# A change to a kernel

A Trainium2 kernel in raw Bass. Each change is traced through the code before it is run; then its result is given, and at the end why.

## The inputs

From the reference program:

~~~python
D_MODEL = 1024
BATCH = 1
SEQ = 256
DEPTH = 1
DEC_BATCH = 8
DEC_SEQ = 1
PAST_LEN = 2048
PAGE_SIZE = 128
N_HEADS = 8
HEAD_DIM = 64
ATTN_WIDTH = N_HEADS * HEAD_DIM
CONV_CH = D_MODEL // 2
CONV_WIDTH = 31
MOBA_BLOCK = 256
MOBA_TOPK = 3
Q_CHUNK = 16
D_FF = ((8 * D_MODEL // 3 + 255) // 256) * 256
EPS = 1e-6
NEG = -1e30
kernel_name = 'moba_conformer_hybrid_step'
_drawn_inputs = setup_inputs
def setup_inputs(seed: int = 0) -> dict:
    key = jax.random.key(seed)
    ks = jax.random.split(key, 24)
    f32 = jnp.float32
    n_pages = PAST_LEN // PAGE_SIZE
    n_used = DEC_BATCH * n_pages
    n_phys = n_used + max(1, n_used // 4)
    nrm = lambda k, shape, s: jax.random.normal(k, shape, f32) * s
    page_table = jax.random.permutation(ks[0], n_phys)[:n_used].reshape(DEC_BATCH, n_pages).astype(jnp.int32)
    w_in_cols = 3 * ATTN_WIDTH + 2 * CONV_CH + 2 * D_MODEL
    return {
        'x_prompt': nrm(ks[1], (BATCH, SEQ, D_MODEL), 1.0),
        'x_sample': nrm(ks[2], (DEC_BATCH, DEC_SEQ, D_MODEL), 1.0),
        'cache_k': nrm(ks[3], (n_phys, PAGE_SIZE, N_HEADS, HEAD_DIM), 1.0),
        'cache_v': nrm(ks[4], (n_phys, PAGE_SIZE, N_HEADS, HEAD_DIM), 1.0),
        'state_conv': nrm(ks[5], (DEC_BATCH, CONV_WIDTH - 1, CONV_CH), 0.5),
        'page_table': page_table,
        'c_prompt': nrm(ks[6], (BATCH, D_MODEL), 1.0),
        'c_sample': nrm(ks[7], (DEC_BATCH, D_MODEL), 1.0),
        'w_ada': nrm(ks[8], (D_MODEL, 6 * D_MODEL), 0.5 * D_MODEL ** -0.5),
        'b_ada': nrm(ks[9], (6 * D_MODEL,), 0.01),
        'g_norm1': 1.0 + nrm(ks[10], (D_MODEL,), 0.02),
        'w_in': nrm(ks[11], (D_MODEL, w_in_cols), D_MODEL ** -0.5),
        'g_q': 1.0 + nrm(ks[12], (HEAD_DIM,), 0.02),
        'g_k': 1.0 + nrm(ks[13], (HEAD_DIM,), 0.02),
        'w_attn_proj': nrm(ks[14], (ATTN_WIDTH, D_MODEL), ATTN_WIDTH ** -0.5),
        'w_dwconv': nrm(ks[15], (CONV_WIDTH, 1, CONV_CH), CONV_WIDTH ** -0.5),
        'b_dwconv': nrm(ks[16], (CONV_CH,), 0.01),
        'g_conv_ln': 1.0 + nrm(ks[17], (CONV_CH,), 0.02),
        'b_conv_ln': nrm(ks[18], (CONV_CH,), 0.01),
        'w_conv_proj': nrm(ks[19], (CONV_CH, D_MODEL), CONV_CH ** -0.5),
        'w_out': nrm(ks[20], (D_MODEL, D_MODEL), D_MODEL ** -0.5),
        'g_norm2': 1.0 + nrm(ks[21], (D_MODEL,), 0.02),
        'w_ffn_in': nrm(ks[22], (D_MODEL, 2 * D_FF), D_MODEL ** -0.5),
        'w_ffn_out': nrm(ks[23], (D_FF, D_MODEL), D_FF ** -0.5),
    }
def setup_inputs(seed=0):
    import zlib
    import numpy as np
    out = dict(_drawn_inputs(seed))
    spreads = {}
    factors = {'b_ada': 2.866,
     'g_norm1': 2.821,
     'g_q': 18.507,
     'g_k': 7.813,
     'b_dwconv': 8.0,
     'g_conv_ln': 23.495,
     'b_conv_ln': 48.583,
     'g_norm2': 8.0}
    for name, (base, spread) in spreads.items():
        noise = np.random.default_rng([zlib.crc32(name.encode()), seed]).standard_normal(out[name].shape)
        drawn = base * np.exp(spread * noise) if base else spread * noise
        out[name] = __import__('jax').numpy.asarray(drawn.astype(out[name].dtype))
    for name, factor in factors.items():
        out[name] = (out[name] * factor).astype(out[name].dtype)
    return out
~~~

## The kernel

This version passes the check below. Parts that the changes do not touch are left out, as marked.

~~~python
from contextlib import ExitStack
import concourse.bass as bass
from concourse import mybir
F32 = mybir.dt.float32
F32R = mybir.dt.float32r
I32 = mybir.dt.int32
U32 = mybir.dt.uint32
ALU = mybir.AluOpType
ACT = mybir.ActivationFunctionType
AX = mybir.AxisListType
P = 128
D = 1024
KD = D // P
S = 256
B = 8
# ... lines 16 to 36 left out
FAR = 1e33
SLOT = 4096
RING = 3
K_RING = 3
V_ADA, V_G1, V_G2, V_BDW, V_GLN, V_BLN, V_GQ, V_GK, V_ROWS = 0, 48, 56, 64, 68, 72, 76, 77, 78
# ... lines 42 to 48 stand in the diff
         + [(f"o{t}", f"out{t // 4}", t % 4, 0, KD) for t in range(8)]
         + [(f"f{4 * n + e}", f"fin{n}", (0, 2, 1, 3)[e], 0, KD) for n in range(FT // 2) for e in range(4)]
         + [(f"y{t}", f"fout{t}", 0, k, min(k + 8, FT)) for t in range(KD) for k in range(0, FT, 8)])
UNIT_RING = 4
AHEAD = UNIT_RING - 1
FIRST_OUT, FIRST_FFN = 2 * KD, 3 * KD
LAST_UNIT = {slot: u for u, (_, slot, _, _, _) in enumerate(UNITS)}
ADA_AFTER = {3: 4, 9: 5, 13: 6, FIRST_OUT + 1: 7, FIRST_OUT + 3: 8, FIRST_OUT + 5: 9}
ADT_AFTER = {5: 4, 11: 5, 15: 6, FIRST_OUT + 2: 7, FIRST_OUT + 4: 8, FIRST_OUT + 6: 9, FIRST_FFN + 5: 10, FIRST_FFN + 9: 11}
TOGETHER = 3
PLACE = dict(zip(SLOTS, [0, 1, 2, 0, 1, 2, 0, 1] + [n % 2 for n in range(B - 1)]))
PLACE.update(conv=2, attn=1, mod4=0, mod5=0, out0=3, mod6=2, out1=4, mod7=0, mod8=2, mod9=0, mod10=3, mod11=4)
PLACE.update({name: (1, 2, 0)[n % 3] for n, name in enumerate(x for x in SLOTS if x[0] == "f")})
BEFORE = {name: next((x for x in reversed(SLOTS[:n]) if PLACE[x] == PLACE[name]), None) for n, name in enumerate(SLOTS)}
LOADS = {name: sum(1 for x in SLOTS[:n + 1] if PLACE[x] == PLACE[name]) for n, name in enumerate(SLOTS)}
FILLS = (["c"] + [f"x{t}" for t in range(8)] + ["vec", "st0", "st1", "adt"]
         + [f"{x}{t}" for x in "qkv" for t in range(4)] + ["a0", "b0", "vn0", "vn1", "vs", "ks", "kn0", "kn1", "so", "a1", "b1"])
for _b in range(B - 1):
    FILLS.append(f"g{FIRST_GATE[_b]}")
    if _b == B - 2:
        FILLS += ["ct", "lnm"]
    FILLS.append(f"g{FIRST_GATE[_b] + 1}")
    FILLS.append(THIRD.get(_b, "lnv"))
# ... lines 72 to 83 stand in the diff
NUMBER = {name: n for n, name in enumerate(FILLS)}
SPLITS = ([("q", t, f"q{t}") for t in range(1, 4)] + [(x, t, f"{x}{t}") for x in "kv" for t in range(4)]
          + [("glu", 0, "a0"), ("glu", 2, "b0"), ("glu", 1, "a1"), ("glu", 3, "b1")])
SPLIT = {name: n for n, (_, _, name) in enumerate(SPLITS)}
ON_POOL = tuple(name for _, _, name in SPLITS if name != "q2")
ON_DVE = tuple(name for _, _, name in SPLITS if name not in ON_POOL)
# ... lines 90 to 96 stand in the diff
CONV_LOOPS = 6
CONV_PART = CT * (TAPS - 1) // CONV_LOOPS
CONV_SPLIT = (6, 6, 8)
def program(nc, x_prompt, x_sample, cache_k, cache_v, state_conv, page_table, c_prompt, c_sample,
            w_ada, b_ada, g_norm1, w_in, g_q, g_k, w_attn_proj, w_dwconv, b_dwconv,
            g_conv_ln, b_conv_ln, w_conv_proj, w_out, g_norm2, w_ffn_in, w_ffn_out,
            y_prompt, y_sample, k_prompt, v_prompt, conv_prompt, k_sample, v_sample, conv_sample):
    with ExitStack() as ctx:
# ... lines 105 to 110 left out
        def sem(name):
            return ctx.enter_context(nc.semaphore(name))
# ... lines 113 to 123 left out
        ident = sb("ident", [P, P])
# ... lines 125 to 136 left out
        vec = vt[:, 0:V_ROWS]
        taps = vt[:, V_ROWS:].rearrange("p (t c) -> p t c", c=CT)
        modT = sb("modT", [P, 48, B + 1])
        cT = sb("cT", [P, KD, 32])
# ... lines 141 to 147 left out
        mrow = sb("mrow", [P, 2, P])
# ... lines 149 to 152 left out
        cmp1, cmp2 = (mrow[0:H, 0, 64 * e:64 * e + 64].rearrange("p (m n) -> p m n", m=NB) for e in range(2))
# ... lines 154 to 227 left out
        qbc = [pb("qbc0"), pb("qbc1")]
        chain = pb("chain")
        psS = pb("psS")
        psT = pb("psT")
# ... lines 232 to 237 stand in the diff
        spread_max, spread_sum = small[:, 0:H], small[:, 16:16 + H]
        pv, pvT, ownT = chain, psT[:, 384:392], small[:, 256:256 + AT * B]
        vec_in, x_in, c_in, st_in, pt_in = sem("vec_in"), sem("x_in"), sem("c_in"), sem("st_in"), sem("pt_in")
        w_full = [sem(f"w_full{n}") for n in range(RING + 2)]
        k_full = [sem(f"k_full{n}") for n in range(K_RING)]
# ... lines 243 to 248 stand in the diff
        pool_step = sem("pool_step")
        acc_full = sem("acc_full")
        acc_free = [sem("acc_free0"), sem("acc_free1")]
        dve_step = sem("dve_step")
# ... lines 253 to 270 left out
        ps_ready, pb_ready, pe_ready, pn_ready = sem("ps_ready"), sem("pb_ready"), sem("pe_ready"), sem("pn_ready")
# ... lines 272 to 282 left out
        def bank_of(name):
            return qbc[int(name[1]) - 2] if name in ("f2", "f3") else acc[NUMBER[name] % 2]
        def when_full(eng, name):
            eng.wait_ge(acc_full, NUMBER[name] + 1)
            return bank_of(name)
        def freed(ins, name):
            return ins.then_inc(acc_free[NUMBER[name] % 2], 1)
        def wait_freed(eng, name):
            eng.wait_ge(acc_free[NUMBER[name] % 2], NUMBER[name] // 2 + 1)
# ... lines 292 to 294 left out
        def unit(u):
            _, slot, t, k0, k1 = UNITS[u]
            n, kn = PLACE[slot], FT if slot[:4] == "fout" else 4 if slot in ("conv", "attn") else KD
# ... lines 298 to 300 left out
        def unit_place_free(eng, u):
            if u >= UNIT_RING:
# ... lines 303 to 306 left out
                else:
                    eng.wait_ge(acc_full, NUMBER[name] + 1)
# ... lines 309 to 320 left out
        def _(sp):
            def load(name):
                dst = slot_at(name)
                before = BEFORE[name]
                if name == "conv":
                    sp.wait_ge(k_used, STEPS // CH * (CH * B - 1))
                if name == "mod4":
                    sp.wait_ge(v_full[CH - 1], 16 * B)
                if name == "out0":
                    sp.wait_ge(v_used, CH * B)
                if name == "out1":
                    sp.wait_ge(pp_ready, B)
                    sp.wait_ge(ownt_ready, 1)
                if before is not None:
                    if before[:3] == "ada":
# ... lines 336 to 341 stand in the diff
                kind, num = name.rstrip("0123456789"), int(name[len(name.rstrip("0123456789")):] or 0)
                def cols(w, c0, n_):
                    return w[:, c0:c0 + n_].rearrange("(k p) n -> p k n", p=P)
                glu0 = 3 * A
                if kind == "ada":
                    parts = [(dst.rearrange("p (k n) -> p k n", k=2),
                              w_ada[2 * P * num:2 * P * num + 2 * P, 0:2 * D].rearrange("(k p) n -> p k n", p=P))]
                elif kind == "mod":
                    parts = [(full, cols(w_ada, 512 * num, 512))]
                elif kind in ("q", "k", "v"):
                    parts = [(full, cols(w_in, A * "qkv".index(kind), A))]
                elif kind == "glu":
                    parts = [(full[:, :, 0:2 * P], cols(w_in, glu0, 2 * P)),
                             (full[:, :, 2 * P:4 * P], cols(w_in, glu0 + C, 2 * P))]
                elif kind == "mix":
                    wide = P * (3 if THIRD.get(num, "")[:1] == "g" else 2)
                    parts = [(full[:, :, 0:wide], cols(w_in, glu0 + 2 * C + P * FIRST_GATE[num], wide))]
                    if num < 4:
                        parts.append((full[:, :, 2 * P:3 * P], cols(w_in, glu0 + C * (num % 2) + P * (num // 2 + 2), P)))
                elif kind in ("conv", "attn"):
                    w = w_conv_proj if kind == "conv" else w_attn_proj
                    parts = [(dst.rearrange("p (k n) -> p k n", k=4), w.rearrange("(k p) n -> p k n", p=P))]
                elif kind == "out":
                    parts = [(full, cols(w_out, 512 * num, 512))]
                elif kind == "fin":
# ... lines 367 to 374 left out
                for d, s in parts:
                    sp.dma_start(d, s).then_inc(w_full[PLACE[name]], 16)
            load(SLOTS[0])
            for t in range(2):
                sp.dma_start(xn[:, t, :], x_prompt[0, t * P:(t + 1) * P, :]).then_inc(x_in, 16)
            sp.dma_start(xn[0:B, 2, :], x_sample[:, 0, :]).then_inc(x_in, 16)
            sp.dma_start(ptable[:, :], page_table.rearrange("(o b) p -> o (b p)", o=1).to_broadcast([P, B * PG]))\
# ... lines 382 to 384 left out
            for e in range(2):
                for t in range(3):
                    wait_freed(sp, f"y{t}{e}")
                    half = slice(512 * e, 512 * e + 512)
                    dst = y_prompt[0, t * P:(t + 1) * P, half] if t < 2 else y_sample[:, 0, half]
                    sp.dma_start(dst, yn[0:dst.shape[0], t, half]).then_inc(stored, 16)
            sp.wait_ge(stored, 16 * 15)
        @block.gpsimd
        def _(pool):
# ... lines 394 to 399 left out
            step(g.memset(ident[:, :], 0.0))
            g.affine_select(out=ident[:, :], in_=ident[:, :], compare_op=ALU.not_equal, fill=1.0,
# ... lines 402 to 482 left out
            def add_taps(b, part):
                for i in conv_part(b, part):
# ... lines 485 to 488 left out
                    g.tensor_tensor(cvT[:, t, 0:S], cvT[:, t, 0:S], cprod[:, i % CONV_RING, :], ALU.add)\
                        .then_inc(conv_added, 1)
            pool.wait_ge(rows_ready, 1)
            pool.wait_ge(acc_full, NUMBER["vec"] + 1)
# ... lines 493 to 497 left out
            for name in ON_POOL:
# ... lines 499 to 503 left out
                if name == "v0":
                    pool.wait_ge(acc_full, NUMBER[LAST_FILL["k"]] + 1)
# ... lines 506 to 512 left out
            for b in range(B):
                add_taps(b, 0)
                if b == 0:
                    pool.wait_ge(acc_full, NUMBER["b1"] + 1)
# ... lines 517 to 525 left out
        def _(act):
            def func(out, in_, f, **kw):
                return nc.scalar.activation(out, in_, f, **kw)
            act.dma_start(cn[0:1, :], c_prompt).then_inc(c_in, 16)
            act.dma_start(cn[1:B + 1, :], c_sample).then_inc(c_in, 16)
            act.wait_ge(c_in, 32)
            func(cn, cn, ACT.Silu).then_inc(c_silu, 1)
            act.wait_ge(consts, 2)
            bank = when_full(act, "c")
# ... lines 535 to 543 stand in the diff
            for t in range(3):
                rows = slice(0, P if t < 2 else B)
                func(squares[t][rows, :], xn[rows, t, :], ACT.Square, accum_out=rowsq[rows, t:t + 1]).then_inc(row_sq, 1)
            act.wait_ge(row_sq, 3)
            func(rowfac, rowsq, ACT.Sqrt, scale=1.0 / D, bias=eps[:, :]).then_inc(row_root, 1)
            def root(name, n, dst):
                bank = when_full(act, name)
                freed(func(dst, bank[:, 0:R], ACT.Sqrt, scale=1.0 / n, bias=eps[:, :]), name)
            act.dma_start(conv_sample[:, 0:TAPS - 2, :], state_conv[:, 1:TAPS - 1, :]).then_inc(stored, 16)
            bank = when_full(act, "vec")
            freed(func(vt[:, :], bank[:, 0:V_ROWS + TAPS * CT], ACT.Copy), "vec")
            act.wait_ge(ada_used, 4)
            for m in range(2):
                func(firstrows[:, P * m:P * m + P], modbank[m][:, 0:P], ACT.Copy).then_inc(rows_of_mod, 1)
            def raw(name, t):
                bank = when_full(act, f"{name}{t}")
                freed(func(qkvT[:, "qkv".index(name) * 4 + t, :], bank[:, 0:R], ACT.Copy), f"{name}{t}")
# ... lines 561 to 566 left out
            def high(name):
# ... lines 568 to 570 left out
                if SPLIT[name] >= PRE_RING:
                    act.wait_ge(acc_full, NUMBER[SPLITS[SPLIT[name] - PRE_RING][2]] + 1)
                func(part, w, ACT.Copy).then_inc(phi_ready, 1)
            act.wait_ge(gs1_ready, 1)
            for t in range(H_BY_DVE, KD):
                func(hT[:, t, 0:S], hT[:, t, 0:S], ACT.Identity, scale=gs[:, t, 0:1], bias=modT[:, t, 0:1])\
                    .then_inc(h_by_act, 1)
            high("q1")
            for t in range(KD):
# ... lines 580 to 582 left out
                func(hhi[:, t, :], hT[:, t, :], ACT.Copy).then_inc(hhi_ready, 1)
# ... lines 584 to 597 left out
            func(qroot, chain[:, 0:32].rearrange("p (t b) -> p t b", t=4), ACT.Sqrt, scale=1.0 / DH, bias=eps[:, :])\
# ... lines 599 to 605 left out
            func(qsplit[32:32 + B, :], psS[32:32 + B, :], ACT.Copy).then_inc(qs_ready, 1)
            func(qsplit[0:B, :], psS[0:B, :], ACT.Copy).then_inc(qs_ready, 1)
            func(snat, psS[0:B, :].rearrange("p (a n) -> p a n", a=2), ACT.Copy).then_inc(qs_ready, 1)
# ... lines 609 to 671 left out
            def split_weights(u):
                if u < len(UNITS):
# ... lines 674 to 676 left out
                    func(whi[:, place, 0:n, :], w, ACT.Copy).then_inc(whi_ready, 1)
            def conv_rows():
                act.wait_ge(ln_s, 1)
                for t in range(CT):
                    func(cvT[:, t, :], cvT[:, t, :], ACT.Silu, scale=vec[:, V_GLN + t:V_GLN + t + 1],
                         bias=vec[:, V_BLN + t:V_BLN + t + 1]).then_inc(cv_ready, 1)
                act.wait_ge(stored, 16 * 9)
                for t in range(CT):
                    act.wait_ge(cv_ready, t + 1)
                    func(chi[:, t, :], cvT[:, t, :], ACT.Copy).then_inc(rhi_ready, 1)
            def values(b):
                act.wait_ge(v_used, CH * (b + 1))
                func(pvm[:, :], pv[:, :], ACT.Copy).then_inc(pvm_ready, 1)
# ... lines 690 to 693 left out
                for e in range(2):
                    rows = slice(DH * e, DH * e + DH)
                    func(oT[rows, :, S + b], pvT[rows, e:H:2], ACT.Copy).then_inc(o_ready, 1)
            for b in range(B):
# ... lines 698 to 707 left out
                act.wait_ge(pb_ready, b + 1)
# ... lines 709 to 719 left out
                for t, (c0, c1) in enumerate(((0, P), (P, 384))):
                    func(pr[:, c0:c1], pr[:, c0:c1], ACT.Copy, scale=prin[:, t:t + 1]).then_inc(pn_ready, 1)
# ... lines 722 to 727 left out
                func(prT[:, :], psT[:, 0:384], ACT.Copy).then_inc(pc_ready, 1)
# ... lines 729 to 741 left out
                func(oT[DH * j:DH * j + DH, i, 0:S], psO[DH * j:DH * j + DH, 0:S], ACT.Copy).then_inc(po_ready, 1)
# ... lines 743 to 747 left out
            def split_row(t, ready):
                act.wait_ge(ready, t + 1)
                func(xhi[:, t, :], hT[:, t, :], ACT.Copy).then_inc(xhi_ready, 1)
            for n_unit, (name, _, _, _, k1) in enumerate(UNITS):
# ... lines 752 to 755 left out
                if n_unit == 5:
                    act.wait_ge(ownt_ready, 2)
                    act.wait_ge(po_ready, B)
                    for t in range(AT):
                        func(ahi[:, t, :], oT[:, t, :], ACT.Copy).then_inc(rhi_ready, 1)
# ... lines 761 to 764 left out
                if name == f"o{KD - 1}":
                    func(es[:, 0:1], eps[:, :], ACT.Sqrt)
                    act.wait_ge(ss2_ready, 1)
                    func(rstd, chain[:, 0:R], ACT.Sqrt, scale=1.0 / D, bias=eps[:, :]).then_inc(root2_ready, 1)
                    mod_rows(10)
                    for t in range(KD):
# ... lines 771 to 773 left out
                        func(hT[:, t, 0:S], hT[:, t, 0:S], ACT.Identity, scale=gs[:, t, 0:1],
                             bias=modT[:, 24 + t, 0:1]).then_inc(h2_ready, 1)
                        split_row(t, h2_ready)
                if name[0] == "f" and int(name[1:]) % 2 == 0:
# ... lines 778 to 781 left out
                    freed(func(tmp2[:, n % 2, :], bank[:, 0:R], ACT.Silu), name)
                if name in ("y4", "y7") and k1 == FT:
                    e = int(name[1:]) // 5
                    for t in range(3):
                        rows = P if t < 2 else B
                        bank = when_full(act, f"y{t}{e}")
                        freed(func(yn[0:rows, t, 512 * e:512 * e + 512], bank[0:rows, :], ACT.Copy), f"y{t}{e}")
        @block.vector
        def _(dve):
# ... lines 791 to 801 left out
            at_lanes = mark(v.tensor_tensor(lanes[:, :], lanes[:, :], ident[:, :], ALU.mult))
            at_sel = mark(v.tensor_reduce(pageof[:, :], ident[:, :].rearrange("p (q r) -> p q r", q=PC), AX.X, ALU.add))
            dve.wait_ge(dve_step, at_lanes)
            at_lane = mark(v.tensor_reduce(lane[:, :], lanes[:, :], AX.X, ALU.add))
            dve.wait_ge(dve_step, at_sel)
            step(v.tensor_tensor(pagesel, ptable[:, :].rearrange("p (b c q) -> p b c q", b=B, q=PC),
                                 pageof[:, :].unsqueeze(1).unsqueeze(1).to_broadcast([P, B, CH, PC]), ALU.mult))
            step(v.tensor_reduce(pagesum, pagesel, AX.X, ALU.add))
            dve.wait_ge(dve_step, at_lane)
            v.tensor_scalar(rowof[:, :, :], pagesum, float(P // PC), lane[:, :], ALU.mult, ALU.add).then_inc(rows_ready, 1)
            v.tensor_reduce(quad[:, :], ident[:, :].rearrange("p (e r) -> p e r", e=QU), AX.X, ALU.add).then_inc(sel_ready, 1)
            v.tensor_reduce(stepof[:, :, :], ident[:, :].rearrange("p (c j h) -> p c h j", c=CH, h=H), AX.X, ALU.add)\
                .then_inc(sel_ready, 1)
            mark(v.tensor_scalar(bars[:, :], ident[0:H, 0:H], NEG, None, ALU.mult))
            for t in range(KD):
                bank = when_full(dve, f"x{t}")
                freed(v.tensor_copy(xT[:, t, :], bank[:, 0:R]), f"x{t}")
            dve.wait_ge(row_root, 1)
            step(v.reciprocal(rowfac, rowfac))
            for t in range(3):
                n = P if t < 2 else B
                v.tensor_scalar(rowdiag[0:n, P * t:P * t + n], ident[0:n, 0:n], rowfac[0:n, t:t + 1], None, ALU.mult)\
# ... lines 824 to 827 left out
            step(v.tensor_tensor(hT[:, :, :], xT[:, :, :], spread_factor.unsqueeze(1).to_broadcast([P, KD, R]), ALU.mult))
            def state_taps(e):
                bank = when_full(dve, f"st{e}")
                tiles = slice(2 * e, 2 * e + 2)
                w = taps[:, 0:TAPS - 1, tiles].rearrange("p n t -> p t n").unsqueeze(2).to_broadcast([P, 2, B, TAPS - 1])
                scr = cvT[:, tiles, :].rearrange("p t r -> p (t r)")[:, 0:2 * B * (TAPS - 1)].rearrange("p (t b n) -> p t b n", t=2, b=B)
                freed(v.tensor_tensor(scr, bank[:, 0:2 * B * (TAPS - 1)].rearrange("p (t b n) -> p t b n", t=2, b=B), w,
                                      ALU.mult), f"st{e}")
                wait_freed(dve, f"st{e}")
                v.tensor_reduce(cvs[:, tiles, :], scr, AX.X, ALU.add)
            wait_freed(dve, "vec")
            step(v.tensor_scalar(vec[:, V_GQ:V_GQ + 1], vec[:, V_GQ:V_GQ + 1], DH ** -0.5, None, ALU.mult))
            for e in range(2):
                state_taps(e)
            dve.wait_ge(ada_used, 4)
# ... lines 843 to 854 stand in the diff
                                     vec[:, g_row:g_row + KD].unsqueeze(2).to_broadcast([P, KD, B + 1]), ALU.mult))
            bank = when_full(dve, "adt")
            freed(v.tensor_tensor(modT[:, 0:16, :], bank[:, :].rearrange("p (t b) -> p t b", t=16)[:, :, 0:B + 1],
                                  vec[:, V_ADA:V_ADA + 16].unsqueeze(2).to_broadcast([P, 16, B + 1]), ALU.add), "adt")
            wait_freed(dve, "adt")
# ... lines 860 to 862 left out
            step(v.tensor_tensor(hT[:, :, S:R], hT[:, :, S:R], modT[:, 0:KD, 1:B + 1], ALU.add))
            for t in range(H_BY_DVE):
                v.tensor_scalar(hT[:, t, 0:S], hT[:, t, 0:S], gs[:, t, 0:1], modT[:, t, 0:1],
                                ALU.mult, ALU.add).then_inc(h_ready, 1)
# ... lines 867 to 876 left out
            v.scalar_tensor_tensor(qsn, qT[:, :, S:R], vec[:, V_GQ:V_GQ + 1], qroot, ALU.mult, ALU.mult).then_inc(qsn_ready, 1)
            dve.wait_ge(qs_ready, 1)
            v.tensor_tensor(qsplit[32:32 + B, :], psS[32:32 + B, :], qsplit[32:32 + B, :].bitcast(F32),
                            ALU.subtract).then_inc(qlo_ready, 1)
            def head_norm(n):
# ... lines 882 to 888 left out
                v.scalar_tensor_tensor(tile, tile, vec[:, g:g + 1], factor, ALU.mult, ALU.mult).then_inc(norm_read, 1)
            def multiply(b, half):
# ... lines 891 to 897 left out
                v.tensor_tensor(prod[:, :, :], k_place[chunk % K_RING][:, g:g + n, :],
                                qbc[b % 2][:, :].unsqueeze(1).to_broadcast([P, n, A]), ALU.mult).then_inc(k_used, 1)
            def add_up(b, half):
                n = PER_STEP
                dve.wait_ge(k_used, STEPS * b + half + 1)
                v.tensor_reduce(sall[:, b % 2, n * half:n * half + n, :].rearrange("p g h -> p (g h)"),
                                prod[:, :, :].rearrange("p g (h d) -> p (g h) d", d=DH), AX.X, ALU.add)\
# ... lines 905 to 917 left out
            v.memset(chain[:, :], 0.0).then_inc(chain_zero, 1)
# ... lines 919 to 921 left out
            def own_scores():
# ... lines 923 to 925 left out
                v.tensor_tensor(soq[:, 1, :].rearrange("p (b h) -> p b h", b=B),
                                soq[:, 0, 0:H].unsqueeze(1).to_broadcast([B, B, H]),
                                ident[0:B, 0:B].unsqueeze(2).to_broadcast([B, B, H]), ALU.mult).then_inc(so_ready, 1)
# ... lines 929 to 932 left out
            def samples_convolution():
# ... lines 934 to 938 left out
                v.tensor_tensor(cvT[:, :, S:R], cvT[:, :, S:R], cvs[:, :, :], ALU.add).then_inc(ln_c, 1)
# ... lines 940 to 961 left out
            for b in range(B):
# ... lines 963 to 991 left out
                v.tensor_reduce(pmx[:, 1:2], pr[:, P:384], AX.X, ALU.max, negate=True).then_inc(pb_ready, 1)
# ... lines 993 to 1024 left out
                v.tensor_scalar(dg, ident[0:H, 0:H], nmx, None, ALU.mult).then_inc(dg_ready, 1)
# ... lines 1026 to 1031 left out
                v.tensor_tensor(s1[:, :, :], s1[:, :, :], spread_max.unsqueeze(1).to_broadcast([P, PG + 1, H]),
                                ALU.add).then_inc(s2_ready, 1)
# ... lines 1034 to 1037 left out
                v.tensor_reduce(es, s1[:, 0:PG, :].rearrange("p g h -> p h g"), AX.X, ALU.add).then_inc(es_ready, 1)
# ... lines 1039 to 1065 left out
            for t in range(1, KD):
                conv_branch(t)
                if t == 1:
                    dve.wait_ge(own_ready, B)
                    step(v.tensor_tensor(powns[32:32 + B, :, :], powns[32:32 + B, :, :],
                                         ident[32:32 + B, 32:32 + B].unsqueeze(2).to_broadcast([B, B, H]), ALU.mult))
                    step(v.tensor_reduce(pown, powns[32:32 + B, :, :].rearrange("p b h -> p h b"), AX.X, ALU.add))
                    v.tensor_tensor(vrow.rearrange("p (h d) -> p h d", d=DH), vrow.rearrange("p (h d) -> p h d", d=DH),
                                    pown.unsqueeze(2).to_broadcast([B, H, DH]), ALU.mult).then_inc(ownrow_ready, 1)
                if t == 5:
                    dve.wait_ge(ownt_ready, 1)
                    dve.wait_ge(o_ready, 2 * B)
                    v.tensor_tensor(oT[:, :, S:R], oT[:, :, S:R], ownT.rearrange("p (t b) -> p t b", b=B), ALU.add)\
# ... lines 1079 to 1088 left out
            for t in range(KD):
                split_weights(KD + t + AHEAD)
                if KD + t - 1 in ADT_AFTER:
                    modulation(ADT_AFTER[KD + t - 1])
                gated = cvT[:, 2 + t % 2, :]
                bank = when_full(dve, f"ap{t}")
                freed(v.tensor_tensor(gated, bank[:, 0:R], gates[:, t, :], ALU.mult), f"ap{t}")
                wait_freed(dve, f"ap{t}")
                v.tensor_tensor(hT[:, t, :], hT[:, t, :], gated, ALU.add).then_inc(mix_ready, 1)
                if t >= 1:
                    split_row(t - 1, 0)
            def gated_add(name, gt, t, out_sem):
                bank = when_full(dve, name)
                step(v.tensor_tensor(cvs[:, 0, :], bank[:, S:R], modT[:, gt + t, 1:B + 1], ALU.mult))
                freed(v.scalar_tensor_tensor(xT[:, t, 0:S], bank[:, 0:S], modT[:, gt + t, 0:1], xT[:, t, 0:S],
                                             ALU.mult, ALU.add), name)
                v.tensor_tensor(xT[:, t, S:R], xT[:, t, S:R], cvs[:, 0, :], ALU.add).then_inc(out_sem, 1)
            split_row(KD - 1, 0)
            for t in range(8):
                split_weights(FIRST_OUT + t + AHEAD)
                if FIRST_OUT + t - 1 in ADT_AFTER:
                    modulation(ADT_AFTER[FIRST_OUT + t - 1])
                gated_add(f"o{t}", 16, t, x2_ready)
                dve.wait_ge(x2_ready, t + 1)
                wait_freed(dve, f"o{t}")
                at_square = mark(v.tensor_tensor(sq[:, t, :], xT[:, t, :], xT[:, t, :], ALU.mult))
                if t >= 1:
# ... lines 1116 to 1123 stand in the diff
            step(v.tensor_tensor(hT[:, :, S:R], xT[:, :, S:R], rstd[:, S:R].unsqueeze(1).to_broadcast([P, KD, B]),
                                 ALU.mult))
            step(v.tensor_tensor(hT[:, :, S:R], hT[:, :, S:R], gs[:, :, 1:B + 1], ALU.mult))
            step(v.tensor_tensor(hT[:, :, S:R], hT[:, :, S:R], modT[:, 24:24 + KD, 1:B + 1], ALU.add))
# ... lines 1128 to 1134 left out
            for n_unit in range(FIRST_FFN, len(UNITS)):
                split_weights(n_unit + AHEAD)
                if n_unit - 1 in ADT_AFTER:
                    modulation(ADT_AFTER[n_unit - 1])
                name, _, _, _, k1 = UNITS[n_unit]
                if name[0] == "f" and int(name[1:]) % 2 == 1:
                    n = int(name[1:]) // 2
                    bank = when_full(dve, name)
                    wait_freed(dve, f"f{2 * n}")
                    freed(v.tensor_tensor(hT[:, n % 2, :], bank[:, 0:R], tmp2[:, n % 2, :], ALU.mult), name)
# ... lines 1145 to 1154 left out
        def _(pe):
            mm = nc.tensor.matmul
            def bank_for(name):
                n = NUMBER[name]
                if n >= 2 and name not in ("f2", "f3"):
                    pe.wait_ge(acc_free[n % 2], n // 2)
                return bank_of(name)
# ... lines 1162 to 1168 left out
            bank = bank_for("c")
            n9 = B + 1
            for t in range(KD):
                ins = nc.tensor.transpose(bank[:, n9 * t:n9 * t + n9], cn[:, P * t:P * t + P], ident[0:n9, 0:n9])
            ins.then_inc(acc_full, 1)
            def sums(name, src, nk, lhsT=ones):
                bank = bank_for(name)
                for k in range(nk):
                    ins = mm(bank[:, 0:R], lhsT[:, :], src[:, k, :], start=k == 0, stop=k == nk - 1)
# ... lines 1178 to 1193 stand in the diff
                    for m in range(4):
                        for t in range(4):
                            c = 512 * m + P * t
                            ins = mm(modbank[m][32 * t:32 * t + 32, 0:P], cT[:, kk, :], w[:, kk % 2, c:c + P],
                                     start=kk == 0, stop=kk == KD - 1)
# ... lines 1199 to 1202 left out
            for t in range(KD):
                bank = bank_for(f"x{t}")
                for r in range(2):
                    nc.tensor.transpose(bank[:, P * r:P * r + P], xn[:, r, P * t:P * t + P], ident[:, :])
                nc.tensor.transpose(bank[:, S:R], xn[0:B, 2, P * t:P * t + P], ident[0:B, 0:B]).then_inc(acc_full, 1)
            pe.wait_ge(consts, 2)
            pe.wait_ge(row_diag, 3)
            for t in range(3):
                n = P if t < 2 else B
                ins = mm(spread_factor[:, P * t:P * t + n], ones[0:n, :], rowdiag[0:n, P * t:P * t + n], start=True, stop=True)
            ins.then_inc(row_spread, 1)
            pe.wait_ge(vec_in, 16 * 11)
            bank = bank_for("vec")
            nc.tensor.transpose(bank[:, 0:V_ROWS], vecn, ident[0:V_ROWS, 0:V_ROWS])
            nc.tensor.transpose(bank[:, V_ROWS:V_ROWS + TAPS * CT], tapn, ident[0:TAPS * CT, 0:TAPS * CT]).then_inc(acc_full, 1)
            pe.wait_ge(st_in, 32)
            for e in range(2):
                bank = bank_for(f"st{e}")
                for t in range(2):
                    for r in range(2):
                        c = 240 * t + 120 * r
                        ins = nc.tensor.transpose(bank[:, c:c + 120], stn[:, r, P * (2 * e + t):P * (2 * e + t) + P],
                                                  ident[0:120, 0:120])
                ins.then_inc(acc_full, 1)
            for n in range(1, 4):
                first_modulation(n)
            bank = bank_for("adt")
            for m in range(4):
# ... lines 1231 to 1234 left out
                ins = nc.tensor.transpose(bank[:, P * m:P * m + P], firstrows[:, P * m:P * m + P], ident[:, :])
            ins.then_inc(acc_full, 1)
            def tile(name, w, t, src, k0=0, k1=KD):
                bank = bank_for(name) if k0 == 0 else acc[NUMBER[name] % 2]
                for k in range(k0, k1):
                    if name == "q0" and k < H_BY_DVE:
                        pe.wait_ge(h_ready, k + 1)
                    elif name == "q0":
                        pe.wait_ge(h_by_act, k - H_BY_DVE + 1)
                    ins = mm(bank[:, 0:R], w[:, k, P * t:P * t + P], src[:, k, :], start=k == 0, stop=k == KD - 1)
                if k1 == KD:
                    ins.then_inc(acc_full, 1)
            def split(name, k0=0, k1=KD):
# ... lines 1248 to 1250 left out
                bank = bank_for(name) if k0 == 0 else acc[NUMBER[name] % 2]
                for k in range(k0, k1):
                    if name == "q1":
                        pe.wait_ge(hlo_ready, k + 1)
                    mm(bank[:, 0:R], high[:, k, :], hlo[:, k, :], start=k == 0, stop=False)
                    mm(bank[:, 0:R], low[:, k, :], hhi[:, k, :], start=False, stop=False)
                    ins = mm(bank[:, 0:R], high[:, k, :], hhi[:, k, :], start=False, stop=k == KD - 1)
                if k1 == KD:
                    ins.then_inc(acc_full, 1)
            def to_rows(name, src, c0, n):
# ... lines 1261 to 1263 left out
                ins.then_inc(acc_full, 1)
# ... lines 1265 to 1270 left out
            def prompt_scores(h):
                rws, t = slice(DH * (h % 2), DH * (h % 2) + DH), h // 2
                pe.wait_ge(pb_ready, h)
                mm(psS[:, 0:P], qT[rws, t, 0:P], kT[rws, t, 0:P], start=True, stop=True)
                mm(psS[:, P:384], qT[rws, t, P:S], kT[rws, t, 0:S], start=True, stop=True).then_inc(ps_ready, 1)
# ... lines 1276 to 1301 left out
            mm(chain[:, 0:32], halves[:, :], qsq.rearrange("p t b -> p (t b)"), start=True, stop=True).then_inc(qsq_summed, 1)
# ... lines 1303 to 1342 left out
            ins.then_inc(acc_full, 1)
# ... lines 1344 to 1348 left out
            def split_unit(u, hi, lo, ready=None):
# ... lines 1350 to 1359 left out
                ins.then_inc(acc_full if k1 == nk else part_used, 1)
# ... lines 1361 to 1381 left out
            for b in range(B):
# ... lines 1383 to 1392 left out
                for c in range(CH):
                    ins = mm(gate_[:, QU * c:QU * c + QU], stepof[:, c, :], gsT[:, :], start=True, stop=True)
                ins.then_inc(gate_ready, 1)
                if b == 0:
                    pe.wait_ge(so_ready, 1)
                    bank = bank_for("so")
                    mm(bank[:, 0:B * H], ones[0:B, :], soq[:, 1, :], start=True, stop=True).then_inc(acc_full, 1)
# ... lines 1400 to 1409 left out
                mm(mask_, posal[:, 0, :], posal[:, 1, :], start=True, stop=False)
                for e in range(QU):
                    ins = mm(mask_.rearrange("p (c j h) -> p c j h", c=CH, h=H), inquad[0:H, e, :],
                             blocks[:, e].unsqueeze(2).to_broadcast([H, CH, PC, H]), start=False, stop=e == QU - 1)
# ... lines 1414 to 1419 left out
                nc.tensor.transpose(turned_, m1, ident[:, :]).then_inc(m1t_ready, 1)
# ... lines 1421 to 1424 left out
                mm(spread_max, ones[0:H, :], dg, start=True, stop=True).then_inc(mb_ready, 1)
# ... lines 1426 to 1430 left out
                for t in range(3):
                    ins = nc.tensor.transpose(psT[:, P * t:P * t + P], pr[:, P * t:P * t + P], ident[:, :])
# ... lines 1433 to 1440 left out
                mm(spread_sum, ones[:, :], es, start=True, stop=True).then_inc(tot_ready, 1)
                rws, vcols = slice(DH * j, DH * j + DH), slice(DH * b, DH * b + DH)
                pe.wait_ge(pc_ready, b + 1)
                mm(psO[rws, 0:S], vnat[:, 0, vcols], prT[:, 0:S], start=True, stop=False)
                mm(psO[rws, P:S], vnat[:, 1, vcols], prT[:, S:384], start=False, stop=True).then_inc(pp_ready, 1)
# ... lines 1446 to 1449 left out
                        pe.wait_ge(ln_c, 2)
                        sums("lnv", lnsq, CT)
                    prompt_scores(b + 1)
                if b in THIRD:
# ... lines 1454 to 1459 stand in the diff
            conv_unit(1)
            turn_values(B - 1)
            for t in range(2, KD):
                conv_unit(t)
                if t == 4:
                    pe.wait_ge(ownrow_ready, 1)
                    for k in range(AT):
                        ins = mm(ownT[:, B * k:B * k + B], vrow[:, P * k:P * k + P], ident[32:32 + B, 32:32 + B],
# ... lines 1468 to 1478 left out
            first = range(FIRST_FFN, FIRST_FFN + TOGETHER)
            for n in first:
                pe.wait_ge(wlo_ready, n + 1)
            banks = [bank_for(UNITS[n][0]) for n in first]
            for k in range(KD):
                pe.wait_ge(xlo_ready, KD + k + 1)
                for n, bank in zip(first, banks):
                    place = n % UNIT_RING
                    mm(bank[:, 0:R], whi[:, place, k, :], xlo[:, k, :], start=k == 0, stop=False)
                    mm(bank[:, 0:R], wlo[:, place, k, :], xhi[:, k, :], start=False, stop=False)
                    ins = mm(bank[:, 0:R], whi[:, place, k, :], xhi[:, k, :], start=False, stop=k == KD - 1)
                    if k == KD - 1:
                        ins.then_inc(acc_full, 1)
            for n in range(FIRST_FFN + TOGETHER, FIRST_FFN + 2 * FT):
                split_unit(n, xhi, xlo)
                modulation_after(n)
            for n in range(FIRST_FFN + 2 * FT, len(UNITS)):
# ... lines 1496 to 1523 left out
~~~

## The check

Each version is built for the chip and then run in the instruction-level simulator with its race detector on. The run must end, and the outputs must be finite and agree with the reference within bounds. A version can fail by a data race, a semaphore race, a deadlock, NaN or inf, wrong values, a read of memory that it has not written, or a refusal by the build. The simulator fills memory that was never written with NaN and refuses most reads of bytes that still belong to an earlier tile.

## Change 1, to the kernel above

~~~diff
--- before.py
+++ after.py
@@ -42,7 +42,7 @@
 THIRD = {0: "a2", 1: "b2", 2: "a3", 3: "b3", 4: "g10", 5: "g13"}
 FIRST_GATE = (0, 2, 4, 6, 8, 11, 14)
 SLOTS = (["ada0", "ada1", "ada2", "ada3", "q", "k", "v", "glu"] + [f"mix{n}" for n in range(B - 1)]
-         + ["conv", "attn", "mod4", "mod5", "out0", "mod6", "out1", "mod7", "mod8", "mod9"]
+         + ["conv", "attn", "mod4", "out0", "mod5", "mod6", "out1", "mod7", "mod8", "mod9"]
          + ["fin0", "mod10", "fin1", "mod11", "fin2"] + [f"fin{n}" for n in range(3, FT // 2)]
          + [f"fout{n}" for n in range(KD)])
 UNITS = ([(f"{name}{t}", slot, t, 0, 4) for name, slot in (("cp", "conv"), ("ap", "attn")) for t in range(8)]
@@ -72,12 +72,6 @@
 for _u, (_name, _, _, _k0, _) in enumerate(UNITS):
     if _k0 == 0:
         FILLS.append(_name)
-    if _u in ADA_AFTER:
-        FILLS.append(f"ada{ADA_AFTER[_u]}")
-    if _u in ADT_AFTER:
-        FILLS.append(f"adt{ADT_AFTER[_u]}")
-    if _u == FIRST_FFN - 1:
-        FILLS += ["ada10", "ada11"]
     if _u == LAST_UNIT["fout4"]:
         FILLS += ["y00", "y10", "y20"]
 FILLS += ["y01", "y11", "y21"]
@@ -90,7 +84,6 @@
 PRE_RING = 4
 H_BY_DVE = 5
 LAST_FILL = {"q": "q3", "k": "k3", "v": "v3", "glu": "b1"}
-LAST_FILL.update({f"mod{n}": f"ada{n}" for n in range(4, 12)})
 for _b in range(B - 1):
     LAST_FILL[f"mix{_b}"] = THIRD.get(_b, f"g{FIRST_GATE[_b] + 1}")
 CONV_RING = 4
@@ -232,6 +225,7 @@
         small = pb("small")
         psO = psT
         firstrows, modbank = prod[:, 0, :], [qbc[0], qbc[1], psS, psT]
+        modrow_bank, modcol_bank = psS[:, 0:P], chain[:, 0:P]
         spread_factor = small[:, 0:R]
         normbank = [psS, psT, chain, small, psS, psT]
         sums_, gate_, mask_, turned_ = small[:, 0:QU], small[0:H, 8:8 + NB], small[:, 0:P], small[0:H, P:2 * P]
@@ -243,6 +237,7 @@
         v_full = [sem(f"v_full{n}") for n in range(CH)]
         k_used, v_used = sem("k_used"), sem("v_used")
         ada_used, rows_of_mod = sem("ada_used"), sem("rows_of_mod")
+        mod_full, mod_copied, mod_turned_full, mod_added = sem("mod_full"), sem("mod_copied"), sem("mod_turned_full"), sem("mod_added")
         consts = sem("consts")
         lanes_ready, rows_ready, sel_ready = sem("lanes_ready"), sem("rows_ready"), sem("sel_ready")
         prod_ready, conv_added = sem("prod_ready"), sem("conv_added")
@@ -336,6 +331,8 @@
                         sp.wait_ge(ada_used, int(before[3:]) + 1)
                     elif before in LAST_UNIT:
                         sp.wait_ge(wlo_ready, LAST_UNIT[before] + 1)
+                    elif before[:3] == "mod":
+                        sp.wait_ge(mod_full, int(before[3:]) - 3)
                     else:
                         sp.wait_ge(acc_full, NUMBER[LAST_FILL[before]] + 1)
                 full = dst.rearrange("p (k n) -> p k n", k=KD)
@@ -535,9 +532,9 @@
             freed(func(cT[:, :, 0:B + 1], bank[:, 0:KD * (B + 1)].rearrange("p (k b) -> p k b", k=KD), ACT.Copy), "c")
             def mod_rows(n):
                 if n >= 6:
-                    act.wait_ge(acc_full, NUMBER[f"adt{n - 2}"] + 1)
-                bank = when_full(act, f"ada{n}")
-                freed(func(mrow[:, n % 2, :], bank[:, 0:P], ACT.Copy), f"ada{n}")
+                    act.wait_ge(mod_turned_full, n - 5)
+                act.wait_ge(mod_full, n - 3)
+                func(mrow[:, n % 2, :], modrow_bank, ACT.Copy).then_inc(mod_copied, 1)
             act.wait_ge(x_in, 48)
             squares = [prod[:, 1:3, :].rearrange("p a n -> p (a n)"), hT[:, 0:4, :].rearrange("p t r -> p (t r)")[:, 0:D],
                        hT[:, 4:8, :].rearrange("p t r -> p (t r)")[:, 0:D]]
@@ -843,12 +840,11 @@
             for m in range(2, 4):
                 v.tensor_copy(firstrows[:, P * m:P * m + P], modbank[m][:, 0:P]).then_inc(rows_by_dve, 1)
             def modulation(n):
-                bank = when_full(dve, f"adt{n}")
-                ins = v.tensor_tensor(modT[:, 4 * n:4 * n + 4, :],
-                                      bank[:, 0:P].rearrange("p (t b) -> p t b", t=4)[:, :, 0:B + 1],
-                                      vec[:, V_ADA + 4 * n:V_ADA + 4 * n + 4].unsqueeze(2).to_broadcast([P, 4, B + 1]),
-                                      ALU.add)
-                freed(ins, f"adt{n}")
+                dve.wait_ge(mod_turned_full, n - 3)
+                v.tensor_tensor(modT[:, 4 * n:4 * n + 4, :],
+                                modcol_bank.rearrange("p (t b) -> p t b", t=4)[:, :, 0:B + 1],
+                                vec[:, V_ADA + 4 * n:V_ADA + 4 * n + 4].unsqueeze(2).to_broadcast([P, 4, B + 1]),
+                                ALU.add).then_inc(mod_added, 1)
             def norm_scale(g_row, scale):
                 step(v.tensor_scalar(gs[:, :, :], modT[:, scale:scale + KD, :], 1.0, None, ALU.add))
                 step(v.tensor_tensor(gs[:, :, :], gs[:, :, :],
@@ -1116,8 +1112,7 @@
                     dve.wait_ge(dve_step, at_square)
                     v.tensor_tensor(sq[:, 0, :], sq[:, 0, :], sq[:, t, :], ALU.add).then_inc(x2_sq, 1)
                     dve.wait_ge(x2_sq, t)
-            wait_freed(dve, "adt8")
-            wait_freed(dve, "adt9")
+            dve.wait_ge(mod_added, 6)
             norm_scale(V_G2, 32)
             dve.wait_ge(root2_ready, 1)
             step(v.reciprocal(rstd, rstd))
@@ -1178,16 +1173,20 @@
                 ins.then_inc(acc_full, 1)
             def modulation(n):
                 w = slot_ready(f"mod{n}")
-                bank = bank_for(f"ada{n}")
+                if n == 4:
+                    pe.wait_ge(pb_ready, B)
+                else:
+                    pe.wait_ge(mod_copied, n - 4)
                 for kk in range(KD):
                     for t in range(4):
-                        ins = mm(bank[32 * t:32 * t + 32, 0:P], cT[:, kk, :], w[:, kk, P * t:P * t + P],
+                        ins = mm(modrow_bank[32 * t:32 * t + 32, :], cT[:, kk, :], w[:, kk, P * t:P * t + P],
                                  start=kk == 0, stop=kk == KD - 1)
-                ins.then_inc(acc_full, 1)
+                ins.then_inc(mod_full, 1)
             def mod_turned(n):
-                wait_freed(pe, f"ada{n}")
-                bank = bank_for(f"adt{n}")
-                nc.tensor.transpose(bank[:, 0:P], mrow[:, n % 2, :], ident[:, :]).then_inc(acc_full, 1)
+                pe.wait_ge(mod_copied, n - 3)
+                if n > 4:
+                    pe.wait_ge(mod_added, n - 4)
+                nc.tensor.transpose(modcol_bank, mrow[:, n % 2, :], ident[:, :]).then_inc(mod_turned_full, 1)
             def first_modulation(n):
                 w = slot_ready(f"ada{n}", 2)
                 for kk in range(2 * n, 2 * n + 2):
@@ -1454,6 +1453,7 @@
                     tile(THIRD[b], mix, 2, hT, k1=4)
             def square_sum():
                 pe.wait_ge(x2_sq, KD - 1)
+                pe.wait_ge(mod_added, 6)
                 mm(chain[:, 0:R], ones[:, :], sq[:, 0, :], start=True, stop=True).then_inc(ss2_ready, 1)
             weigh_values(B - 1)
             conv_unit(0)
~~~

### Trace

1. The hunks, in order.
- `SLOTS`: `out0` and `mod5` swap; touches load order, `BEFORE`, `LOADS`, `w_full`.
- `FILLS`: `ada4..11` and `adt4..11` leave; `NUMBER` shifts, touching `acc` banks, `acc_full`, `acc_free`.
- `LAST_FILL` loses the `mod` entries.
- New views `modrow_bank = psS[:, 0:P]`, `modcol_bank = chain[:, 0:P]`.
- Four new semaphores: `mod_full`, `mod_copied`, `mod_turned_full`, `mod_added`.
- SP `load`: `mod_full >= n-3` when `before` is `mod{n}`.
- ACT `mod_rows`: reads `psS`, writes `mrow`, new waits.
- DVE `modulation`: reads `chain`, increments `mod_added`.
- DVE: two `wait_freed` become `mod_added >= 6`.
- PE `modulation`, `mod_turned`: write `psS`, `chain`, new waits.
- PE `square_sum`: adds `mod_added >= 6`.

2. Load order. Places: `mod4=0, mod5=0, out0=3, out1=4`. The swap leaves `BEFORE` and `LOADS` unchanged, since the two names sit in different places. Does SP block at `out0` on `v_used >= CH*B` before `mod5` is issued? The values are weighed by `weigh_values(B - 1)` before `conv_unit(0)`; `mod5` is needed after unit 9. No cycle. `mod5` then waits `mod_full >= 4-3 = 1`, raised by the last matmul of `modulation(4)`. The Trainium skill, "PSUM — Partial Sum Buffer", states that matmuls complete in program order, so the slot is read out. `mod7` (before `mod5`) waits 2, `mod8` (before `mod6`) 3, `fin0` at place 1 follows `attn`. The counts match n-3.

3. The counters, assuming the eight modulations run in order 4..11 on each engine. For n=4: PE raises `mod_full` to 1; ACT waits 1, raises `mod_copied` to 1; `mod_turned(4)` waits 1, raises `mod_turned_full` to 1; DVE waits 1, raises `mod_added` to 1. For n=7: PE waits `mod_copied >= 3` (copy of 6 done, `psS` free); ACT waits `mod_turned_full >= 2` (transpose 5 has read `mrow[:, 1]`); `mod_turned(7)` waits `mod_copied >= 4` and `mod_added >= 3`. For n=11: 7, 6, 8, 7. Each semaphore has one incrementing engine, so no wait is met by a foreign increment. `mod_added >= 6` means 4..9 are added, which covers the old `adt8`, `adt9`.

4. Modulations 10 and 11. The old `FILLS` put `ada10`, `ada11` back to back after `o7`. PE `modulation(11)` now waits `mod_copied >= 7`, the copy by `mod_rows(10)`. ACT at `o7` waits `ss2_ready`, then runs `mod_rows(10)`, which waits `mod_turned_full >= 5` and `mod_full >= 7`. If `square_sum` stood after both PE calls, PE would wait on ACT and ACT on `ss2_ready`: a cycle. The calls stand in lines 1468 to 1478, left out. A test on the passing code: `ada11` takes its bank after fill `o7` is freed, and `sq[:, 7]` follows `wait_freed(dve, "o7")`, so neither order is excluded. This step stays open.

5. `square_sum` waiting on `mod_added >= 6`. DVE runs `modulation(ADT_AFTER[FIRST_OUT + t - 1])`; key `FIRST_OUT+6` gives 9 at t=7, before `gated_add("o7")`. PE's `mod_turned(9)` follows unit `o6`, ahead of `o7`. The wait is met without a cycle, and the read of `chain[:, 0:P]` for 9 precedes the write `chain[:, 0:R]`.

6. `psS` as `modrow_bank`. The last earlier writer is `prompt_scores(7)`; `pb_ready >= B` comes from the DVE reduce over `pr`, an SBUF copy in place of the scores. `prompt_scores(h)` reuses the bank behind `pb_ready >= h`, where the increment follows the DVE reads of head h-1, so `pb_ready >= 8` covers head 7; the reading lines are in 963 to 991, left out. Each `[32t:32t+32]` output is its own quadrant with `start=kk == 0`, so the four groups keep their own written-bits. All 128 partitions and 128 columns are written before ACT's copy.

7. `chain` as `modcol_bank`, first use. `pv = chain` holds the weighted values. ACT `values(b)` waits `v_used`, then reads `pv[:, :]` and raises `pvm_ready`. `mod_turned(4)` comes after unit 5 and has only `mod_copied >= 1`. Is the read in `values(7)` finished? PE issues `turn_values(B - 1)` after `conv_unit(1)`, before units 2 to 5; it turns `pvm` into `pvT`, so it must wait on `pvm_ready`. That wait is left out, but the data flow requires it, and it precedes the transpose on PE's queue. The suspicion closes on that order.

8. `chain` between 9 and 10. `square_sum` writes `chain[:, 0:R]`; ACT reads it in `func(rstd, chain[:, 0:R], ACT.Sqrt ...).then_inc(root2_ready, 1)`. `mod_turned(10)`, after unit `FIRST_FFN+5`, overwrites `chain[:, 0:P]` with waits `mod_copied >= 7` and `mod_added >= 6`. `mod_copied` 7 comes from `mod_rows(10)`, issued on ACT right after the `Sqrt`. A further chain exists: DVE waits `root2_ready >= 1`, forms `hT` from `rstd`; ACT's `h2_ready` and `split_row` follow, and PE waits `xlo_ready >= KD+k+1` for the first FFN units before unit `FIRST_FFN+5`. The `Sqrt` read is complete by then.

9. The `acc` ring. Sixteen fills leave, in odd runs, so parity changes. Old order near the start: `cp0..cp3, ada4, cp4, cp5, adt4`. `bank_for` waits `acc_free[n % 2] >= n // 2`, computed from `NUMBER`, which adapts. The exception is `f2`, `f3`: they fill `qbc`, skip the wait, yet `freed` raises `acc_free[NUMBER % 2]`. Old: `f0`, `f1` followed `ada10`, `ada11`. New: they follow `o6`, `o7`. `f0` waits for `o6` freed, `f1` for `o7`, both by DVE. `f0` is freed by ACT's `Silu`; `f2` on the same parity is freed by ACT after it; `f1`, `f3` by DVE in order. `f4` waits for `f2`'s count, which includes `f0`. Each parity still counts in fill order.

10. Waits lost with the removed fills. `wait_freed(pe, "ada{n}")` is replaced by `mod_copied >= n-3`. PE's bank waits on `ada`/`adt` also tied PE to ACT and DVE progress. Readers of `modT`: `gated_add("o0")` reads rows 16.. written by DVE `modulation(4)`, many DVE steps earlier with semaphore waits between. `o4` reads row 20 from `modulation(5)`, also earlier. ACT reads `modT[:, 24+t]` behind DVE work that follows `mod_added >= 6`. Rows 40..47 from 10 and 11 are read by the `y` adds much later on DVE. With `adt8` gone, `wait_freed(dve, f"o{t}")` is still DVE's own count.

11. `mrow` aliases `cmp1`, `cmp2` of the sample loop. ACT's write for n=4 follows `mod_full >= 1`, at the same place in ACT's queue as before, after the sample loop and after PE's unit 3. Operands: fp32 transposes and matmuls into PSUM, one PSUM input per DVE op, no GpSimd access; no new memory.

12. Weighing. No printed line gives a certain fault. The open point is the order of `square_sum` against PE's modulations 10 and 11 (step 4), a possible deadlock that the printed lines do not show. The riskiest new access is the transpose into `chain`: for n=4 closed by `turn_values(B - 1)`, for `square_sum` by `pe.wait_ge(mod_added, 6)`, for n=10 by the `root2_ready` chain. The forecast is a pass.

Verdict before the run: it passes the check (chance of passing: 62 in 100).

### Result

The version passed the check. It also gave the right result on a Trainium2 chip.

## Why change 1 passed

A near version failed with a data race:

~~~text
PsumBankConflict: PSUM bank conflict (core 0): PE WRITE(psS) and the earlier DVE READ(psS) both use PSUM bank 5, partitions 0-31, and nothing orders them: the earlier instruction is DVE instruction #363 and engine PE is only synchronized with DVE instructions through #359.
Prior Instruction I-2666 : DVE TensorTensor wait:S[mod_turned_full]>=2 out=[dt.float32@modT_set+180:[[432, 128], [1, 36]]] in=[dt.float32@psS_set+128:[[512, 128], [32, 4], [1, 9]], dt.float32@vt_set+20:[[202, 128], [1, 4], [0, 9]]] op=AluOpType.add  update:S[mod_added]++1
[cut]
~~~

From that version to this one:

~~~diff
--- before.py
+++ after.py
@@ -226,5 +226,5 @@
         psO = psT
         firstrows, modbank = prod[:, 0, :], [qbc[0], qbc[1], psS, psT]
-        modrow_bank, modcol_bank = psS[:, 0:P], psS[:, P:2 * P]
+        modrow_bank, modcol_bank = psS[:, 0:P], chain[:, 0:P]
         spread_factor = small[:, 0:R]
         normbank = [psS, psT, chain, small, psS, psT]
@@ -1454,4 +1454,5 @@
             def square_sum():
                 pe.wait_ge(x2_sq, KD - 1)
+                pe.wait_ge(mod_added, 6)
                 mm(chain[:, 0:R], ones[:, :], sq[:, 0, :], start=True, stop=True).then_inc(ss2_ready, 1)
             weigh_values(B - 1)
~~~

The weakest place is the PSUM home of the two new views. The Trainium skill, "PSUM — Partial Sum Buffer", states the rule: two engines on one bank and quadrant at once collide, even on disjoint columns.

The near version had `modrow_bank, modcol_bank = psS[:, 0:P], psS[:, P:2 * P]`. Its prior instruction is DVE `modulation(5)`: it waits `mod_turned_full>=2`, writes `modT` at 180 = 20 × 9 and reads `psS` at +128. The PE write is cut from the message. It is likely the first matmul of `modulation(6)` on partitions 0-31, whose printed wait, `mod_copied >= 2`, ties it to ACT and not to DVE.

With `modcol_bank = chain[:, 0:P]`, `psS` is touched in modulations 4 to 11 by PE and ACT only, ordered by `mod_full` and `mod_copied`. On `chain`, `mod_turned` waits `mod_added >= n - 4` before overwriting, for n above 4.

The move puts the view under `square_sum`'s write of `chain[:, 0:R]`. The added `pe.wait_ge(mod_added, 6)` orders that write after the read for n=9; a version without it: not run. In the kernel before the change, each `ada` and `adt` fill took an `acc` bank through `bank_for`, which waits on `acc_free`.

The trace in hindsight. The forecast was right. It rested on steps 3, 5 and 8: the counters, `mod_added >= 6` before `square_sum`, and the `root2_ready` chain before `mod_turned(10)`. One phrase of step 9 is false: the fills do not all leave in odd runs, since `ada10` and `ada11` leave as a pair; the step's conclusion does not depend on it, because the waits are computed from `NUMBER`. The trace did not name the bank rule as the reason the two views sit apart. The pass settles step 4: there is no cycle between `square_sum` and modulation 11. Step 6 (the readers behind `pb_ready`), step 7 (an inferred `pvm_ready` wait in `turn_values`), step 8 (the link from `root2_ready` to `xlo_ready`) and step 11 (the place of `mod_rows(4)` on ACT) rested on left-out lines; the race detector reported nothing there.

To carry over. When a PSUM result moves out of a semaphore-guarded ring into a slice of another tensor, list every engine that touches that bank and quadrant, not only those columns, and find for each PE write the wait that covers the last ACT and DVE read.
